# A change to a kernel

A Trainium2 kernel in raw Bass. Each change is traced through the code before it is run; then its result is given, and at the end why.

## The inputs

From the reference program:

~~~python
D_MODEL = 2048
BATCH = 1
SEQ = 256
DEPTH = 1
CHUNK = 64
N_MEM = 256
POOL_WINDOWS = (2, 4, 8, 16)
POOL_GROUPS = len(POOL_WINDOWS)
POOL_WIDTH = D_MODEL
POOL_GROUP_DIM = POOL_WIDTH // POOL_GROUPS
SSD_EXPAND = 2
SSD_INNER = SSD_EXPAND * D_MODEL
SSD_HEAD_DIM = 64
SSD_HEADS = SSD_INNER // SSD_HEAD_DIM
SSD_GROUPS = 8
SSD_STATE = 128
SSD_CONV = 4
SSD_CONV_DIM = SSD_INNER + 2 * SSD_GROUPS * SSD_STATE
N_BRANCH = 2
IN_COLS = POOL_WIDTH + SSD_INNER + SSD_CONV_DIM + SSD_HEADS + N_BRANCH * D_MODEL
X_HEADS = 4
X_HEAD_DIM = 128
X_WIDTH = X_HEADS * X_HEAD_DIM
D_FF = 5632
EPS = 1e-6
kernel_name = "hybrid_pool_ssd_macaron_sandwich_block"
~~~

The reference program's inputs, by name, type and shape:

~~~text
x: float32 [1, 256, 2048]
mem: float32 [1, 256, 2048]
ffn1_pre_g: float32 [1, 2048]
ffn1_w1: float32 [1, 2048, 5632]
ffn1_w3: float32 [1, 2048, 5632]
ffn1_w2: float32 [1, 5632, 2048]
ffn1_post_g: float32 [1, 2048]
mix_pre_g: float32 [1, 2048]
w_in: float32 [1, 2048, 16448]
b_gate: float32 [1, 4096]
pool_w: float32 [1, 4, 512, 512]
pool_scale: float32 [1, 2048]
w_pool_out: float32 [1, 2048, 2048]
conv_w: float32 [1, 4, 6144]
conv_b: float32 [1, 6144]
dt_bias: float32 [1, 64]
a_log: float32 [1, 64]
d_skip: float32 [1, 64]
ssd_norm_g: float32 [1, 4096]
w_ssd_out: float32 [1, 4096, 2048]
w_mix_out: float32 [1, 2048, 2048]
mix_post_g: float32 [1, 2048]
xattn_pre_g: float32 [1, 2048]
mem_norm_g: float32 [1, 2048]
w_q: float32 [1, 2048, 512]
w_k: float32 [1, 2048, 512]
w_v: float32 [1, 2048, 512]
w_xo: float32 [1, 512, 2048]
xattn_post_g: float32 [1, 2048]
ffn2_pre_g: float32 [1, 2048]
ffn2_w1: float32 [1, 2048, 5632]
ffn2_w3: float32 [1, 2048, 5632]
ffn2_w2: float32 [1, 5632, 2048]
ffn2_post_g: float32 [1, 2048]
~~~

## The kernel

This version passes the check below. Parts that the changes do not touch are left out, as marked.

~~~python
from contextlib import ExitStack
import concourse.bass as bass
from concourse import mybir
ALU = mybir.AluOpType
ACT = mybir.ActivationFunctionType
F32 = mybir.dt.float32
F32R = mybir.dt.float32r
BF16 = mybir.dt.bfloat16
AX = mybir.AxisListType
P = 128
RING = 4
AHEAD = 3
CK = 2
NCOL = 512
# ... lines 15 to 21 left out
def hybrid_block(nc, x, mem, ffn1_pre_g, ffn1_w1, ffn1_w3, ffn1_w2, ffn1_post_g, mix_pre_g, w_in, b_gate,
# ... lines 23 to 26 left out
    _, S, D = x.shape
# ... lines 28 to 33 left out
    T = S // P
    KD = D // P
    M = NCOL // P
    NJ = D // NCOL
    NP = DFF // NCOL
    CD = KD // CK
    CF = DFF // P // CK
# ... lines 41 to 47 stand in the diff
    def plan(name, chunks):
        start = jobs[names[-1]][1] + jobs[names[-1]][2] if names else 0
        jobs[name] = (len(names), start, chunks)
        names.append(name)
    def plan_ffn(f):
        for j in range(NP):
            plan(("gate", f, j), CD)
            plan(("up", f, j), CD)
# ... lines 56 to 113 left out
    def use(k, name):
        return areas[k].index(name) + 1
# ... lines 116 to 119 left out
    def pre_use(k, name):
        return [n for n in splits[k] if n[0][:3] == "pre"].index(name) + 1
    with ExitStack() as ctx:
        def at(name, kb, shape, dt=F32):
            return nc.alloc_sbuf_tensor_at(name, shape, dt, offset=BASE + int(kb * KB))
        raw = at("raw", 0, [P, RING, CK, NCOL])
        wh = at("wh", 16, [P, RING, CK, NCOL], F32R)
        wl = at("wl", 32, [P, RING, CK, NCOL], F32R)
        res = at("res", 48, [P, T, D])
        uh = at("uh", 64, [P, KD, S], F32R)
        ul = at("ul", 80, [P, KD, S], F32R)
        hidh = at("hidh", 96, [P, DFF // P, S], F32R)
        hidl = at("hidl", 140, [P, DFF // P, S], F32R)
        H = at("H", 140, [P, DFF // P, S])
# ... lines 134 to 143 stand in the diff
        F = at("F", 184, [P, T, D])
        mixh = at("mixh", 96, [P, KD, S], F32R)
        mixl = at("mixl", 112, [P, KD, S], F32R)
        poolh = at("poolh", 128, [P, M, S], F32R)
        pooll = at("pooll", 132, [P, M, S], F32R)
        pool_x = at("pool_x", 148, [P, M, S])
# ... lines 150 to 164 left out
        E = at("E", 140, [P, HPG, 2 * P])
# ... lines 166 to 200 left out
        V = at("V", 148, [P, T, NCOL])
# ... lines 202 to 230 left out
        J = ctx.enter_context(nc.psum_tensor("J", [P, 2, T, NCOL], F32))
        A = ctx.enter_context(nc.psum_tensor("A", [P, 2, T, NCOL], F32))
# ... lines 233 to 239 left out
        def sem(name):
            return ctx.enter_context(nc.semaphore(name))
# ... lines 242 to 245 left out
        used = sem("used")
# ... lines 247 to 250 left out
        t_moved = [sem("t_moved0"), sem("t_moved1")]
# ... lines 252 to 270 left out
        x_form_high = sem("x_form_high")
        x_form_low = sem("x_form_low")
        formed = sem("formed")
        form_high = sem("form_high")
        form_low = sem("form_low")
# ... lines 276 to 330 left out
        half_squares = sem("half_squares")
        v_moved = sem("v_moved")
        attended = sem("attended")
        o_high = sem("o_high")
        o_low = sem("o_low")
        stored = sem("stored")
# ... lines 337 to 349 stand in the diff
            return per * ((NP - 1) * f + o) + n
        def kept_count(f, blocks):
            return NP * f + 1 + blocks
        def column_two(f, which):
            return slot((which, f, 0)) == 1
# ... lines 355 to 390 left out
        def _(sp):
            chunk = [0]
            def load(src, i=None, per=0, view=None, top=False):
                c = chunk[0]
# ... lines 395 to 401 left out
                chunk[0] += 1
# ... lines 403 to 406 left out
            def load_x(k):
                xs = x[0].rearrange("(t p) d -> p t d", p=P)
                if k == 0:
                    c = slice(0, NCOL // 2)
                    sp.dma_start(res[:, :, c], xs[:, :, c]).then_inc(x_first, 16)
                elif k in (1, 2, 4, 5):
                    q = {1: 0, 2: 1, 4: 2, 5: 3}[k]
                    c = slice(q * NCOL + (NCOL // 2 if q == 0 else 0), (q + 1) * NCOL)
                    sp.dma_start(res[:, :, c], xs[:, :, c]).then_inc(x_loaded[q], 16)
            def ffn(f, w1, w3, w2, first_ahead=lambda k: None):
# ... lines 417 to 421 left out
                with sp.Fori(0, (NP - 1) // 2) as i:
                    for o in range(2):
                        chunk[0] = pair_chunk(f, o)
                        col = bass.ds(i * (2 * NCOL) + (1 + o) * NCOL, NCOL)
                        for which, k in pair_order(f):
                            load(panel((w1 if which == "gate" else w3)[0], k, col), i, 2 * PAIR, top=(k == 0))
                chunk[0] = first(("down", f, 0))
# ... lines 429 to 432 left out
                chunk[0] = end(("down", f, NJ - 1))
# ... lines 434 to 482 left out
        def _(pool):
# ... lines 484 to 522 left out
            pool.wait_ge(used, end(("down", 0, NJ - 1)))
# ... lines 524 to 531 left out
            pool.wait_ge(t_moved[1], use(1, "csT"))
# ... lines 533 to 566 left out
            pool.wait_ge(used, end(("ssd_out", NJ - 1)))
# ... lines 568 to 582 left out
        def _(pe):
            chunk = [0]
# ... lines 585 to 594 left out
            def token_chunks(name, xh, xl, ks, last_k, i=None, per=0, before=None, over=False, begin=lambda k, t: k == 0):
                o = tok(slot(name))
                for k in ks:
# ... lines 598 to 610 left out
                    for kk in range(CK):
                        for t in range(T):
                            a = xh[:, k * CK + kk, t * P:(t + 1) * P]
                            mm = nc.tensor.matmul(o[:, t], a, wl[:, r, kk], start=False,
                                                  stop=(over or k == last_k) and kk == CK - 1, skip_group_check=over)
                    mm.then_inc(used, 1)
            def last_by_half(name, xh, xl, n):
                o = tok(slot(name))
                held = [(k, take()) for k in range(n - HALVES[name], n)]
                for t in range(T):
                    for k, r in held:
                        for kk in range(CK):
# ... lines 623 to 625 left out
                            mm = nc.tensor.matmul(o[:, t], a, wl[:, r, kk], start=False, stop=(k == n - 1 and kk == CK - 1))
                        if t == T - 1:
                            mm.then_inc(used, 1)
                    if t == 0:
                        mm.then_inc(half_done, 1)
            def feature_chunks(name, xh, xl, ks, last_k, i=None, per=0, before=None):
                o = feat(slot(name))
                for k in ks:
# ... lines 634 to 636 left out
                    for kk in range(CK):
                        a, b = xh[:, k * CK + kk], xl[:, k * CK + kk]
                        for m in range(M):
# ... lines 640 to 643 left out
                            mm = nc.tensor.matmul(o[:, m], l, a, start=False,
                                                  stop=(k == last_k and kk == CK - 1), skip_group_check=True)
                    mm.then_inc(used, 1)
            def claim_area(k, name, i=None, per=1):
                n = use(k, name) - 1
                if n >= 1:
                    pe.wait_ge(t_moved[k], lin(n, i, per))
# ... lines 651 to 653 left out
            def pass_chunk(name, n, k, order, feature=False, after_first=lambda: None):
# ... lines 655 to 661 left out
                for p, which in enumerate(order):
                    if which == "low_x" and k % 2 == 0:
                        pe.wait_ge(half_low[a], pre_use(a, area_name))
                    elif which == "low_x":
                        pe.wait_ge(t_moved[a], use(a, area_name))
                    elif which == "low_w":
                        pe.wait_ge(low, c + 1)
                    xs = ul if which == "low_x" else uh
                    ws = wl if which == "low_w" else wh
                    for kk in range(CK):
                        begin = k == 0 and kk == 0 and p == 0
                        if feature:
                            for m in range(M):
                                mm = nc.tensor.matmul(feat(slot(name))[:, m], ws[:, r, kk, m * P:(m + 1) * P], xs[:, k * CK + kk],
                                                      start=(begin and m % 2 == 0), stop=False, skip_group_check=True)
                        else:
                            for t in range(T):
                                mm = nc.tensor.matmul(tok(slot(name))[:, t], xs[:, k * CK + kk, t * P:(t + 1) * P], ws[:, r, kk],
                                                      start=begin, stop=False)
                    if p == 0:
                        after_first()
                mm.then_inc(used, 1)
# ... lines 684 to 691 left out
            def turn_res(n, qs):
                for q in qs:
# ... lines 694 to 697 left out
                    claim_area(q % 2, (f"pre{n}", q))
                    turn(q % 2, res[:, :, q * NCOL:(q + 1) * NCOL])
            def turn_half(n, t, q):
                pe.wait_ge(res_ready, updated(n, t, q))
                if t == 0:
                    claim_area(q % 2, (f"pre{n}", q))
# ... lines 704 to 714 left out
            def after_halves(name, n, feature=False):
                idle = J[:, slot(name), 1, 0:P]
# ... lines 717 to 728 left out
            def pre_wait(n):
                def before(k):
                    if k % 2 == 0:
                        q = k // 2
                        pe.wait_ge(t_moved[q % 2], use(q % 2, (f"pre{n}", q)))
                return before
            def turn_rows():
                pe.wait_ge(rows_loaded, 16 * 9)
                widths = (P, 96, 96, 48)
                for n, wd in enumerate(widths):
                    tr = nc.tensor.transpose(J[:, 1, 0, sum(widths[:n]):sum(widths[:n + 1])], rows[0:wd, n, :], ident[0:wd, 0:wd])
                tr.then_inc(cols_ready, 1)
            def ffn(f):
                def turn_hidden():
                    pe.wait_ge(evacuated[slot(("up", f, 0))], moved(("up", f, NP - 1)))
                    claim_area(0, ("hidden", f, NP - 1))
                    turn(0, hid)
                def pair():
                    chunk[0] = first(("gate", f, 0))
                    claim(("gate", f, 0))
                    n = {0: 0, 1: 3}[f]
                    if f == 0:
                        pass_chunk(("gate", f, 0), n, 0, X_FIRST, after_first=lambda: turn_x_half(1))
                        turn_res(n, (1,))
                        pass_chunk(("gate", f, 0), n, 1, X_FIRST)
                        pass_chunk(("gate", f, 0), n, 2, X_FIRST)
                        turn_res(n, (2,))
                        pass_chunk(("gate", f, 0), n, 3, X_FIRST)
                        turn_res(n, (3,))
                        turn_rows()
                    else:
                        after_halves(("gate", f, 0), n)
                    token_chunks(("gate", f, 0), uh, ul, range(4, CD), CD - 1, before=pre_wait(n))
                    if f == 0:
                        pe.wait_ge(cols_ready, 4)
                    claim(("up", f, 0))
                    token_chunks(("up", f, 0), uh, ul, range(CD), CD - 1)
                def product(bank, sh, sl, th, tl, begin, end):
                    nc.tensor.matmul(bank, sl, th, start=begin, stop=False, skip_group_check=True)
                    nc.tensor.matmul(bank, sh, th, start=False, stop=False, skip_group_check=True)
                    return nc.tensor.matmul(bank, sh, tl, start=False, stop=end, skip_group_check=True)
                def seven_products(u, i, o):
                    c, per = pair_chunk(f, o) + UNIT_AT[u], 2 * PAIR
                    r1, r2, k = c % RING, (c + 1) % RING, CK * u
                    t0, t1 = slice(0, P), slice(P, S)
                    begin, end = u == 0, u == SU - 1
                    three = [(A[:, 1, 1], 1, 2), (A[:, 0, 1], 2, 1), (A[:, 1, 0], 0, 0)]
                    pe.wait_ge(high, lin(c + 1, i, per))
                    pe.wait_ge(low, lin(c + 1, i, per))
                    mm = product(A[:, 0, 0], uh[:, k, t0], ul[:, k, t0], wh[:, r1, 0], wl[:, r1, 0], begin, end)
                    if end:
                        mm.then_inc(products, 1)
                    pe.wait_ge(form_high, lin(pair_count(f, o, 2 * SU, 2 * u + 2), i, 4 * SU))
                    pe.wait_ge(form_low, lin(pair_count(f, o, 2 * SU, 2 * u + 2), i, 4 * SU))
                    for bank, xs, ws in three:
                        mm = product(bank, xf_h[:, u, xs], xf_l[:, u, xs], form_h[:, ws], form_l[:, ws], begin, end)
                        if end:
                            mm.then_inc(products, 1)
                    if u == 0:
                        for which in ("gate", "up"):
                            s = slot((which, f, 0))
                            pe.wait_ge(evacuated[s], lin(moved((which, f, 0)) + o, i, 2))
                    product(J[:, 0, 0], uh[:, k + 1, t0], ul[:, k + 1, t0], wh[:, r1, 1], wl[:, r1, 1], begin, end).then_inc(used, 1)
                    product(J[:, 0, 1], uh[:, k + 1, t1], ul[:, k + 1, t1], form_h[:, 3], form_l[:, 3], begin, end)
                    pe.wait_ge(high, lin(c + 2, i, per))
                    pe.wait_ge(low, lin(c + 2, i, per))
                    product(J[:, 1, 0], xf_h[:, u, 3], xf_l[:, u, 3], wh[:, r2, 1], wl[:, r2, 1], begin, end).then_inc(used, 1)
                def formed_pair(i, o):
                    def plain(which, ks):
                        def begin(k, t):
                            return k == SU and t == 1 and column_two(f, which)
                        token_chunks((which, f, 0), uh, ul, ks, CD - 1, i, 2 * PAIR, over=True, begin=begin)
# ... lines 801 to 814 stand in the diff
                        pe.wait_ge(down_low, f * (NP - 1) * M // CK + k + 1)
                pair()
                pe.wait_ge(x_form_high, f + 1)
                pe.wait_ge(x_form_low, f + 1)
                with pe.Fori(0, (NP - 1) // 2) as i:
                    for o in range(2):
                        formed_pair(i, o)
                chunk[0] = first(("down", f, 0))
                for j in range(NJ):
                    name = ("down", f, j)
                    claim(name)
                    before = split_wait if j == 0 else None
                    token_chunks(name, hidh, hidl, range(2), CF - 1, before=before)
# ... lines 828 to 830 left out
                    pe.wait_ge(t_moved[0], use(0, ("hidden", f, NP - 1)))
# ... lines 832 to 835 left out
                chunk[0] = end(("down", f, NJ - 1))
            pe.wait_ge(fill_ready, 1)
            fill(J[:, 1, 1, 0:P], ones, 7)
            pe.wait_ge(ident_loaded, 16)
            pe.wait_ge(first_row_loaded, 16)
            nc.tensor.transpose(J[:, 0, 0, 0:KD], rows[0:KD, 0, :], ident[0:KD, 0:KD]).then_inc(cols_ready, 1)
            turn_x_half(0)
            fill(J[:, 1, 1, 0:P], ident, 6)
# ... lines 844 to 854 left out
            o = J[0:HEADS, slot("dt"), 0, 0:S]
            wdh = wh[:, r].rearrange("p k n -> p (k n)").rearrange("p (k n) -> p k n", n=HEADS)
            wdl = wl[:, r].rearrange("p k n -> p (k n)").rearrange("p (k n) -> p k n", n=HEADS)
            for k in range(KD):
                nc.tensor.matmul(o, wdh[:, k], ul[:, k], start=(k == 0), stop=False)
                nc.tensor.matmul(o, wdh[:, k], uh[:, k], start=False, stop=False)
                mm = nc.tensor.matmul(o, wdl[:, k], uh[:, k], start=False, stop=(k == KD - 1))
            mm.then_inc(used, 1)
# ... lines 863 to 891 left out
            with pe.Fori(0, NJ) as j:
                chunk[0] = first(("gate_a", 0))
# ... lines 894 to 897 left out
            chunk[0] = first("C0")
            token_job("C0")
            def cb(half, pair):
                pe.wait_ge(bc_silu, 2 * half + 2)
                claim_area(1, ("cb", 2 * half + pair))
                for q in range(2):
                    m = 2 * pair + q
                    nc.tensor.matmul(A[:, 1, q, 0:S], bT[:, m, 0:P], cT[:, m, :], start=True, stop=True)
                    mm = nc.tensor.matmul(A[:, 1, q, S:S + P], bT[:, m, P:S], cT[:, m, P:S], start=True, stop=True)
                mm.then_inc(t_ready[1], 1)
# ... lines 908 to 914 left out
            def ssd(i=None):
                pe.wait_ge(w_ready, lin(GROUPS, i, 1) if i is None else i)
                pe.wait_ge(xdt_ready, lin(GROUPS, i, 1) if i is None else i)
                pe.wait_ge(t_moved[0], use(0, ("mid", GROUPS - 1)) - 1 if i is None else lin(use(0, ("mid", 0)) - 3, i, 2))
                nc.tensor.matmul(A[:, 0, 0], mid[:], Xrem[:], start=True, stop=True).then_inc(t_ready[0], 1)
                pe.wait_ge(t_moved[1], use(1, ("Y", GROUPS - 1)) - 1 if i is None else lin(use(1, ("Y", 0)) - 2, i, 1))
                for h in range(HPG):
                    c = slice(h * HEAD_DIM, (h + 1) * HEAD_DIM)
                    nc.tensor.matmul(A[:, 1, 0, c], E[:, h, 0:P], Xdt[:, 0, c], start=True, stop=True)
                    mm = nc.tensor.matmul(A[:, 1, 1, c], E[:, h, P:2 * P], Xdt[:, 1, c], start=True, stop=True)
                mm.then_inc(t_ready[1], 1)
            def turn_x(i=None):
                pe.wait_ge(xc_silu, GROUPS if i is None else i)
                n = use(0, ("xT", 0)) - 1
                pe.wait_ge(t_moved[0], n + 2 * (GROUPS - 1) if i is None else lin(n - 2, i, 2))
# ... lines 930 to 973 left out
            for j in range(NJ):
# ... lines 975 to 977 left out
                for k in range(CD):
                    if j == 0 and k == 3:
                        turn_merged(NJ - 1)
                    if j == 0 and k == CD - 2:
                        pe.wait_ge(t_moved[0], use(0, ("merged", NJ - 1)))
# ... lines 983 to 996 left out
            for t in range(T):
                claim_area(t, f"score{t}")
                for h in range(X_HEADS):
                    mm = nc.tensor.matmul(area(t)[:, h], qT[:, h, t * P:(t + 1) * P], kT[:, h], start=True, stop=True)
                mm.then_inc(t_ready[t], 1)
# ... lines 1002 to 1011 left out
            for mt in range(T):
                pe.wait_ge(t_moved[mt], use(mt, f"probT{mt}"))
            for mt in range(T):
                pe.wait_ge(v_moved, mt + 1)
                for h in range(X_HEADS):
                    mm = nc.tensor.matmul(feat(slot("attend"))[:, h], V[:, mt, h * P:(h + 1) * P], probT[:, mt, h],
                                          start=(mt == 0 and h % 2 == 0), stop=(mt == T - 1), skip_group_check=True)
                    if mt == T - 1 and h % 2 == 1:
                        mm.then_inc(attended, 1)
            for j in range(NJ):
# ... lines 1022 to 1025 left out
                if j == 0:
# ... lines 1027 to 1035 left out
                    for kk in range(CK):
                        for t in range(T):
                            mm = nc.tensor.matmul(o[:, t], ol[:, kk, t * P:(t + 1) * P], wh[:, r, kk], start=False, stop=False)
                    mm.then_inc(used, 1)
# ... lines 1040 to 1047 left out
        def _(act):
# ... lines 1049 to 1051 left out
            def split(c, i=None, per=0, kks=slice(0, CK)):
                r = c % RING
                act.wait_ge(loaded[r], lin(16 * (c // RING + 1), i, 16 * per // RING))
                if i is not None or c >= RING:
                    act.wait_ge(used, lin(c - RING + 1, i, per))
                nc.scalar.activation(wh[:, r, kks], raw[:, r, kks], ACT.Copy).then_inc(high, 1)
# ... lines 1058 to 1066 left out
            def done(i=None, per=0):
                act.wait_ge(used, lin(at_chunk[0], i, per))
            def first_split(r):
                act.wait_ge(loaded[r], 16)
                nc.scalar.activation(wh[:, r], raw[:, r], ACT.Copy).then_inc(high, 1)
# ... lines 1072 to 1087 left out
            def last_squares(name, factor):
# ... lines 1089 to 1093 left out
                for t in range(T):
                    if t == 0:
                        act.wait_ge(half_done, half(name))
                    else:
                        act.wait_ge(used, end(name))
# ... lines 1099 to 1107 left out
            def split_area(k, name, gain, dst):
                act.wait_ge(t_ready[k], use(k, name))
                area_high(k, gain, dst, range(M))
            def area_high(k, gain, dst, ms):
                for m in ms:
                    a = nc.scalar.activation(dst[:, m], area(k)[:, m], ACT.Copy, scale=cols[:, gain + m:gain + m + 1])
                    if m % 2 == 1:
                        a.then_inc(t_high[k], 1)
            def pre_high(n, q):
                split_area(q % 2, (f"pre{n}", q), G_COL[f"pre{n}"] + q * M, uh[:, q * M:(q + 1) * M])
# ... lines 1118 to 1151 left out
            def ffn(f):
                c0 = first(("gate", f, 0))
                gate, up = ("gate", f, 0), ("up", f, 0)
                def silu(gates):
                    for t in range(T):
                        a = nc.scalar.activation(hid[:, t], gates[:, t], ACT.Silu, scale=sr_u[:, t:t + 1])
                    a.then_inc(evacuated[slot(gate)], 1)
                def keep_hidden(i, o):
                    act.wait_ge(hid_loaded, lin(256 * pair_count(f, o, 1, 1), i, 512))
                    for t in range(T):
                        a = nc.scalar.activation(in_blocks(H[:, bass.ds(i * (2 * M) + o * M, M), t * P:(t + 1) * P]), hraw_blocks(t), ACT.Copy)
                    a.then_inc(hid_kept, 1)
                def last_high():
                    act.wait_ge(t_ready[0], use(0, ("hidden", f, NP - 1)))
                    nc.scalar.activation(hidh[:, (NP - 1) * M:NP * M], area(0), ACT.Copy).then_inc(t_high[0], 1)
                def down_split(n):
                    act.wait_ge(hid_kept, kept_count(f, n * CK // M + 1))
                    nc.scalar.activation(hidh[:, n * CK:(n + 1) * CK], H[:, n * CK:(n + 1) * CK], ACT.Copy).then_inc(down_high, 1)
                def pair():
                    to(c0 + CD)
                    act.wait_ge(normed, {0: 1, 1: 4}[f])
                    act.sem_inc(hid_kept, 1)
                    to(c0 + CD + 3)
                    act.wait_ge(x_formed, 4 * (f + 1))
                    nc.scalar.activation(xf_h[:], xf[:], ACT.Copy).then_inc(x_form_high, 1)
                    to(c0 + 2 * CD - AHEAD)
                def form_split(u, h, i, o):
                    act.wait_ge(formed, lin(pair_count(f, o, 3 * SU, 3 * u + (1, 3)[h]), i, 6 * SU))
                    nc.scalar.activation(form_h[:, 2 * h:2 * h + 2], form[:, 2 * h:2 * h + 2], ACT.Copy).then_inc(form_high, 1)
                def formed_unit(u, i, o, between=lambda: None):
                    c, per = pair_chunk(f, o) + UNIT_AT[u], 2 * PAIR
                    form_split(u, 0, i, o)
                    split(c, i, per)
                    between()
                    form_split(u, 1, i, o)
                    split(c + 1, i, per, slice(1, CK))
                def formed_pair(i, o):
                    c, per = pair_chunk(f, o), 2 * PAIR
                    def last_silu():
                        act.wait_ge(used, lin(c - PAIR + GATE_END, i, per))
                        silu(tok(slot(gate)))
                    formed_unit(0, i, o, last_silu)
# ... lines 1194 to 1204 stand in the diff
                    for o in range(2):
                        formed_pair(i, o)
                d0 = first(("down", f, 0))
                at_chunk[0] = d0 - AHEAD
                advance()
                act.wait_ge(used, d0 - PAIR + GATE_END)
                silu(tok(slot(gate)))
# ... lines 1212 to 1225 left out
                for j in range(NJ - 1):
# ... lines 1227 to 1230 left out
                    else:
                        act.wait_ge(evacuated[slot(("up", f, 0))], moved(("up", f, NP - 1)))
# ... lines 1233 to 1240 left out
            def tokens_out(name, dst, i=None, per=0):
                n = f_number(name)
                act.wait_ge(used, lin(end(name), i, per))
                if n >= 1 or i is not None:
                    act.wait_ge(f_turned, lin(n, i, 1))
                for t in range(T):
                    a = nc.scalar.activation(dst[:, t], tok(slot(name))[:, t], ACT.Copy, scale=sr_u[:, t:t + 1])
# ... lines 1248 to 1262 left out
            act.wait_ge(t_moved[1], use(1, "dt"))
# ... lines 1264 to 1269 left out
            def pool_high(g):
                act.wait_ge(pooled_ready, g + 1)
                if g >= 1:
                    act.wait_ge(used, end(f"pw{g - 1}"))
                nc.scalar.activation(poolh[:], win_a[:], ACT.Copy).then_inc(pooled_high, 1)
            def pool_mixed(g):
                to(end(f"pw{g}"))
                done()
                for m in range(M):
                    c = PS_COL + g * M + m
                    a = nc.scalar.activation(mixh[:, g * M + m], feat(slot(f"pw{g}"))[:, m], ACT.Copy, scale=cols[:, c:c + 1])
# ... lines 1281 to 1334 left out
            def finish_z(g0, i=None):
                act.wait_ge(used, lin(end(("z", g0)), i, 2 * CD))
# ... lines 1337 to 1343 left out
            def x_copy(g0, i=None):
                act.wait_ge(t_ready[0], lin(use(0, ("xT", g0)), i, 2))
                nc.scalar.activation(X[:], A[:, 0], ACT.Copy).then_inc(t_moved[0], 1)
# ... lines 1347 to 1409 left out
            for j in range(NJ):
# ... lines 1411 to 1417 left out
                else:
                    to(nxt + 3)
                    act.wait_ge(t_ready[0], use(0, ("merged", j)))
                    nc.scalar.activation(uh[:, j * M:(j + 1) * M], area(0), ACT.Copy).then_inc(t_high[0], 1)
# ... lines 1422 to 1446 left out
            nc.scalar.activation(k_raw[:], tok(slot("k")), ACT.Copy).then_inc(evacuated[slot("k")], 1)
# ... lines 1448 to 1456 left out
            nc.scalar.activation(qT[:], feat(slot("q")), ACT.Copy).then_inc(evacuated[slot("q")], 1)
# ... lines 1458 to 1467 left out
            for mt in range(T):
                act.wait_ge(t_ready[mt], use(mt, f"probT{mt}"))
                nc.scalar.activation(probT[:, mt], area(mt), ACT.Copy).then_inc(t_moved[mt], 1)
            to(end("v"))
            act.wait_ge(half_done, half("v"))
            nc.scalar.activation(V[:, 0], tok(slot("v"))[:, 0], ACT.Copy).then_inc(v_moved, 1)
            done()
            nc.scalar.activation(V[:, 1], tok(slot("v"))[:, 1], ACT.Copy).then_inc(v_moved, 1)
            act.wait_ge(v_moved, T)
            act.sem_inc(evacuated[slot("v")], 1)
            for b in range(2):
                act.wait_ge(attended, b + 1)
                nc.scalar.activation(oh[:, 2 * b:2 * b + 2], feat(slot("attend"))[:, 2 * b:2 * b + 2], ACT.Copy).then_inc(o_high, 1)
# ... lines 1481 to 1493 left out
        def _(dve):
# ... lines 1495 to 1501 left out
            def split(c, i=None, per=0, kks=slice(0, CK)):
                r = c % RING
                dve.wait_ge(high, lin(c + 1, i, per))
                nc.vector.tensor_tensor(wl[:, r, kks], raw[:, r, kks], wh[:, r, kks].bitcast(F32), ALU.subtract).then_inc(low, 1)
# ... lines 1506 to 1514 left out
            def done(i=None, per=0):
                dve.wait_ge(used, lin(at_chunk[0], i, per))
            def first_split(r):
                dve.wait_ge(high, r + 1)
                nc.vector.tensor_tensor(wl[:, r], raw[:, r], wh[:, r].bitcast(F32), ALU.subtract).then_inc(low, 1)
# ... lines 1520 to 1615 left out
            def low_area(k, name, gain, hi, dst, ms):
                for m in ms:
                    if m % 2 == 0:
                        dve.wait_ge(t_high[k], high_use(k, name) - 1 + m // 2)
                    l = nc.vector.scalar_tensor_tensor(out=dst[:, m], in0=area(k)[:, m], scalar=cols[:, gain + m:gain + m + 1],
                                                       in1=hi[:, m].bitcast(F32), op0=ALU.mult, op1=ALU.subtract)
                    if m == 1:
                        l.then_inc(half_low[k], 1)
                    elif m == M - 1:
                        l.then_inc(t_moved[k], 1)
            def pre_low(n, q, ms=range(M)):
                low_area(q % 2, (f"pre{n}", q), G_COL[f"pre{n}"] + q * M, uh[:, q * M:(q + 1) * M], ul[:, q * M:(q + 1) * M], ms)
# ... lines 1628 to 1632 left out
            def pre_norm_behind(n, first_splits=lambda r: None):
# ... lines 1634 to 1646 left out
                if n == 0:
                    dve.wait_ge(cols_ready, 3)
                    nc.vector.tensor_copy(cols[:, KD:], J[:, 1, 0, KD:368]).then_inc(cols_ready, 1)
# ... lines 1650 to 1663 left out
                tr.then_inc(done, 1)
            def ffn(f):
                c0 = first(("gate", f, 0))
                gate, up = ("gate", f, 0), ("up", f, 0)
                def x_forms():
                    def step_of(ins, n):
# ... lines 1670 to 1676 stand in the diff
                    a11, a12 = xv[:, :, 0, 0:P], xv[:, :, 1, 0:P]
                    a21, a22 = xv[:, :, 0, P:S], xv[:, :, 1, P:S]
                    nc.vector.tensor_tensor(xf[:, :, 2], a11, a21, ALU.subtract)
                    step_of(nc.vector.tensor_tensor(xf[:, :, 0], a21, a22, ALU.add), 2)
                    step_of(nc.vector.tensor_tensor(xf[:, :, 1], xf[:, :, 0], a11, ALU.subtract), 3)
                    step_of(nc.vector.tensor_tensor(xf[:, :, 3], a12, xf[:, :, 1], ALU.subtract), 4)
                    dve.wait_ge(x_form_high, f + 1)
                    nc.vector.tensor_tensor(xf_l[:], xf[:], xf_h[:].bitcast(F32), ALU.subtract).then_inc(x_form_low, 1)
                    dve.wait_ge(x_form_low, f + 1)
                def gate_product(ups):
                    for t in range(T):
                        h = nc.vector.scalar_tensor_tensor(out=hid[:, t], in0=ups[:, t], scalar=sr_u[:, t:t + 1],
                                                           in1=hid[:, t], op0=ALU.mult, op1=ALU.mult)
                    h.then_inc(evacuated[slot(up)], 1)
                def last_low():
                    dve.wait_ge(t_high[0], high_use(0, ("hidden", f, NP - 1)))
                    sl = slice((NP - 1) * M, NP * M)
                    nc.vector.tensor_tensor(hidl[:, sl], area(0), hidh[:, sl].bitcast(F32), ALU.subtract).then_inc(t_moved[0], 1)
                def down_split(n):
                    dve.wait_ge(down_high, f * (NP - 1) * M // CK + n + 1)
                    sl = slice(n * CK, (n + 1) * CK)
                    nc.vector.tensor_tensor(hidl[:, sl], H[:, sl], hidh[:, sl].bitcast(F32), ALU.subtract).then_inc(down_low, 1)
                def weight_forms(u, i, o):
                    c, per = pair_chunk(f, o) + UNIT_AT[u], 2 * PAIR
                    r1, r2 = c % RING, (c + 1) % RING
                    for n, r in ((0, r1), (1, r2)):
                        dve.wait_ge(loaded[r], lin(16 * ((c + n) // RING + 1), i, 16 * per // RING))
                    def step_of(ins, n):
                        ins.then_inc(formed, 1)
                        dve.wait_ge(formed, lin(pair_count(f, o, 3 * SU, 3 * u + n), i, 6 * SU))
                    upper_rows = raw[:, r1:r2 + 1, 0] if r1 < r2 else raw[:, r1::r2 - r1, 0]
                    step_of(nc.vector.tensor_tensor(form[:, 0:2], raw[:, r2], upper_rows, ALU.subtract), 1)
                    step_of(nc.vector.tensor_tensor(form[:, 2], raw[:, r2, 1], form[:, 0], ALU.subtract), 2)
                    step_of(nc.vector.tensor_tensor(form[:, 3], raw[:, r1, 1], form[:, 2], ALU.subtract), 3)
                def form_split(u, h, i, o):
                    dve.wait_ge(form_high, lin(pair_count(f, o, 2 * SU, 2 * u + h + 1), i, 4 * SU))
                    sl = slice(2 * h, 2 * h + 2)
                    nc.vector.tensor_tensor(form_l[:, sl], form[:, sl], form_h[:, sl].bitcast(F32), ALU.subtract).then_inc(form_low, 1)
                def sums(i, o):
                    flat = A[:].rearrange("p s t n -> p (s t) n")
                    dve.wait_ge(products, lin(pair_count(f, o, 4, 2), i, 8))
# ... lines 1718 to 1724 stand in the diff
                    dve.wait_ge(seeded, lin(pair_count(f, o, 5, 2), i, 10))
                    nc.vector.tensor_tensor(form[:, 3], flat[:, 2], form[:, 1], ALU.add).then_inc(seeded, 1)
                def add_sums(which, n, i, o):
                    dve.wait_ge(seeded, lin(pair_count(f, o, 5, n - 1), i, 10))
                    s = slot((which, f, 0))
                    nc.vector.tensor_tensor(J[:, s], J[:, s], form[:, 2 * s:2 * s + 2], ALU.add).then_inc(seeded, 1)
                def formed_unit(u, i, o):
                    c, per = pair_chunk(f, o) + UNIT_AT[u], 2 * PAIR
                    weight_forms(u, i, o)
                    form_split(u, 0, i, o)
                    split(c, i, per)
                    form_split(u, 1, i, o)
                    split(c + 1, i, per, slice(1, CK))
# ... lines 1738 to 1744 stand in the diff
                    gate_product(tok(slot(up)))
                    split(c + 3, i, per)
# ... lines 1747 to 1766 stand in the diff
                to(c0 + 2 * CD - AHEAD)
                with dve.Fori(0, (NP - 1) // 2) as i:
                    for o in range(2):
                        formed_pair(i, o)
                d0 = first(("down", f, 0))
                at_chunk[0] = d0 - AHEAD
# ... lines 1773 to 1780 left out
                dve.wait_ge(evacuated[slot(gate)], moved(("gate", f, NP - 1)))
                gate_product(tok(slot(up)))
# ... lines 1783 to 1794 left out
            nc.vector.tensor_copy(cols[:, 0:KD], J[:, 0, 0, 0:KD]).then_inc(cols_ready, 1)
# ... lines 1796 to 1800 left out
            def pool_window(g):
# ... lines 1802 to 1816 left out
                nc.vector.tensor_tensor(win_a[:], win_b[:], pool_x[:], ALU.subtract).then_inc(pooled_ready, 1)
            def pool_low(g):
                dve.wait_ge(pooled_high, g + 1)
                nc.vector.tensor_tensor(pooll[:], win_a[:], poolh[:].bitcast(F32), ALU.subtract).then_inc(pooled_low, 1)
            def pool_mixed(g):
                to(end(f"pw{g}"))
                dve.wait_ge(pw_high, g + 1)
                for m in range(M):
                    c = PS_COL + g * M + m
                    l = nc.vector.scalar_tensor_tensor(out=mixl[:, g * M + m], in0=feat(slot(f"pw{g}"))[:, m],
                                                       scalar=cols[:, c:c + 1], in1=mixh[:, g * M + m].bitcast(F32),
                                                       op0=ALU.mult, op1=ALU.subtract)
# ... lines 1829 to 1858 left out
            dve.wait_ge(t_ready[0], use(0, "rbc"))
            nc.vector.tensor_copy(rbc[:], A[:, 0, 0, 0:S]).then_inc(t_moved[0], 1)
            to(end("pin0"))
            turn_tokens("pin0", f_raw)
            dve.wait_ge(t_moved[0], use(0, "rbc"))
# ... lines 1864 to 1866 left out
            nc.vector.tensor_tensor(dt_rows[:], J[0:HEADS, slot("dt"), 0, 0:S], rbc[0:HEADS], ALU.mult).then_inc(evacuated[slot("dt")], 1)
            to(end("dt") + 2)
            dve.wait_ge(mix_loaded, 64)
            dve.wait_ge(t_ready[1], use(1, "dt"))
            dtr, ab, ex, lg = (dtw[:, n:n + T] for n in (DTR, AB, EX, LG))
            dtv, av = (small[:, n:n + T] for n in (DTV, AV))
            nc.vector.tensor_tensor(dtr, A[:, 1, 0, 0:T * HEADS].rearrange("p (t h) -> p t h", t=T),
                                    dtb_bc[:].unsqueeze(1).to_broadcast([P, T, HEADS]), ALU.add).then_inc(t_moved[1], 1)
# ... lines 1875 to 1894 left out
            dve.wait_ge(t_ready[1], use(1, "cs"))
            link(nc.vector.tensor_copy(small[:, REM], A[:, 1, 1, 0:HEADS]))
            nc.vector.tensor_copy(small[:, CS:CS + T], A[:, 1, 0, 0:T * HEADS].rearrange("p (t h) -> p t h", t=T)).then_inc(t_moved[1], 1)
            for g in range(3):
                to(end(f"pin{g + 1}"))
                turn_tokens(f"pin{g + 1}", f_raw)
                if g == 0:
                    dve.wait_ge(t_ready[1], use(1, "csT"))
                    nc.vector.tensor_copy(cst[:], A[:, 1, 0, 0:P]).then_inc(t_moved[1], 1)
# ... lines 1904 to 1941 left out
            def cb_masked(half, pair):
                dve.wait_ge(t_ready[1], use(1, ("cb", 2 * half + pair)))
# ... lines 1944 to 1948 left out
                l.then_inc(t_moved[1], 1)
# ... lines 1950 to 1953 left out
            dve.wait_ge(t_moved[1], use(1, ("cb", 1)))
# ... lines 1955 to 1961 left out
            def finish_gate(g0, i=None):
                dve.wait_ge(t_ready[1], lin(use(1, ("Y", g0)), i, 1))
                nc.vector.tensor_tensor(yb[:], A[:, 1], yb[:], ALU.add).then_inc(t_moved[1], 1)
                dve.wait_ge(t_ready[0], lin(use(0, ("mid", g0)), i, 2))
                h_sl = slice(g0 * HPG, (g0 + 1) * HPG) if i is None else bass.ds(i * HPG + g0 * HPG, HPG)
                nc.vector.tensor_tensor(by_head(carried[:]), by_head(A[:, 0, 0]),
                                        small[:, AV + 1, h_sl].unsqueeze(2).to_broadcast([P, HPG, HEAD_DIM]),
                                        ALU.mult).then_inc(t_moved[0], 1)
                dve.wait_ge(t_moved[1], lin(use(1, ("Y", g0)), i, 1))
                dve.wait_ge(t_moved[0], lin(use(0, ("mid", g0)), i, 2))
# ... lines 1972 to 1993 left out
            def scale_x(g0, i=None):
                dve.wait_ge(t_moved[0], lin(use(0, ("xT", g0)), i, 2))
# ... lines 1996 to 2002 left out
            def group(i=None):
# ... lines 2004 to 2008 left out
                def subtract(hs):
# ... lines 2010 to 2034 left out
                subtract(range(HPG // 2, HPG)).then_inc(seg_ready, 1)
# ... lines 2036 to 2102 left out
            def merged_low(j):
                dve.wait_ge(t_high[0], high_use(0, ("merged", j)))
                nc.vector.tensor_tensor(ul[:, j * M:(j + 1) * M], area(0), uh[:, j * M:(j + 1) * M].bitcast(F32),
                                        ALU.subtract).then_inc(t_moved[0], 1)
# ... lines 2107 to 2167 left out
            for t in range(T):
                n = slice(t * X_HEADS, (t + 1) * X_HEADS)
                dve.wait_ge(t_ready[t], use(t, f"score{t}"))
                link(nc.vector.tensor_reduce(smax[:, 0, n], area(t), AX.X, ALU.max))
                nc.vector.tensor_scalar(smax[:, 1, n], smax[:, 0, n], sr_q[:, t:t + 1], -1.0, ALU.mult, ALU.mult).then_inc(max_ready, 1)
            for t in range(T):
# ... lines 2174 to 2177 left out
                dve.sem_inc(t_moved[t], 1)
# ... lines 2179 to 2222 left out
~~~

## The check

Each version is built for the chip and then run in the instruction-level simulator with its race detector on. The run must end, and the outputs must be finite and agree with the reference within bounds. A version can fail by a data race, a semaphore race, a deadlock, NaN or inf, wrong values, a read of memory that it has not written, or a refusal by the build. The simulator fills memory that was never written with NaN and refuses most reads of bytes that still belong to an earlier tile.

## Change 1, to the kernel above

~~~diff
--- before.py
+++ after.py
@@ -41,7 +41,7 @@
     CI = INNER // P // CK
     CX = NCOL // P // CK
     WG = HPG * HEAD_DIM
-    SU = 2
+    SU = 3
     assert T == 2 and WG == NCOL and HPG == 8 and NP % 2 == 1 and (2 * CF) % RING == 0
     jobs = {}
     names = []
@@ -134,10 +134,10 @@
         form_h = at("form_h", 96, [P, 4, NCOL], F32R)
         form_l = at("form_l", 104, [P, 4, NCOL], F32R)
         form = at("form", 128, [P, 4, NCOL])
-        xf_h = at("xf_h", 136, [P, SU, 4, P], F32R)
-        xf_l = at("xf_l", 188, [P, SU, 4, P], F32R)
+        xf_h = at("xf_h", 112, [P, SU, 4, P], F32R)
+        xf_l = at("xf_l", 118, [P, SU, 4, P], F32R)
         xv = at("xv", 128, [P, SU, CK, S])
-        xf = at("xf", 132, [P, SU, 4, P])
+        xf = at("xf", 134, [P, SU, 4, P])
         hid = at("hid", 184, [P, T, NCOL])
         turned = at("turned", 192, [P, M, M, T, 32])
         hraw = at("hraw", 196, [P, M, S])
@@ -337,13 +337,13 @@
         def lin(static, i, per):
             return static if i is None else i * per + static
         PAIR = 2 * CD
-        UNIT_AT = (0, 7)
+        UNIT_AT = (0, 5, 9)
         def pair_order(f):
             columns = sorted(("gate", "up"), key=lambda w: slot((w, f, 0)))
-            return ([(w, 0) for w in columns] + [("gate", k) for k in (2, 3, 4, 5, 6)] + [(w, 1) for w in columns]
-                    + [("up", k) for k in (2, 3, 4)] + [("gate", 7)] + [("up", k) for k in (5, 6, 7)])
-        UP_HELD = 12
-        GATE_END = 13
+            return ([(w, 0) for w in columns] + [("gate", k) for k in (3, 4, 5)] + [(w, 1) for w in columns]
+                    + [("gate", 6), ("up", 3)] + [(w, 2) for w in columns] + [("up", 4), ("up", 5), ("gate", 7), ("up", 6), ("up", 7)])
+        UP_HELD = 13
+        GATE_END = 14
         def pair_chunk(f, o):
             return first(("gate", f, 0)) + PAIR * (1 + o)
         def pair_count(f, o, per, n):
@@ -801,14 +801,18 @@
                     c = pair_chunk(f, o)
                     seven_products(0, i, o)
                     chunk[0] = c + 2
-                    plain("gate", range(2, 7))
+                    plain("gate", range(3, 6))
                     seven_products(1, i, o)
                     chunk[0] = c + UNIT_AT[1] + 2
-                    plain("up", range(2, 5))
+                    plain("gate", range(6, 7))
+                    plain("up", range(3, 4))
+                    seven_products(2, i, o)
+                    chunk[0] = c + UNIT_AT[2] + 2
+                    plain("up", range(4, 6))
                     pe.wait_ge(seeded, lin(pair_count(f, o, 5, 4), i, 10))
                     plain("gate", range(7, 8))
                     pe.wait_ge(seeded, lin(pair_count(f, o, 5, 5), i, 10))
-                    plain("up", range(5, 8))
+                    plain("up", range(6, 8))
                 def split_wait(k):
                     if k < (NP - 1) * M // CK:
                         pe.wait_ge(down_high, f * (NP - 1) * M // CK + k + 1)
@@ -1194,11 +1198,14 @@
                     for n in range(2, UNIT_AT[1]):
                         split(c + n, i, per)
                     formed_unit(1, i, o)
+                    for n in range(UNIT_AT[1] + 2, UNIT_AT[2]):
+                        split(c + n, i, per)
+                    formed_unit(2, i, o)
                     act.wait_ge(form_low, lin(pair_count(f, o, 2 * SU, 2 * SU), i, 4 * SU))
                     act.wait_ge(products, lin(pair_count(f, o, 4, 1), i, 8))
                     nc.scalar.activation(form[:, 0], A[:, 0, 0], ACT.Copy).then_inc(product_kept, 1)
                     keep_hidden(i, o)
-                    for n in range(UNIT_AT[1] + 2, PAIR):
+                    for n in range(UNIT_AT[2] + 2, PAIR):
                         split(c + n, i, per)
                 pair()
                 with act.Fori(0, (NP - 1) // 2) as i:
@@ -1670,7 +1677,8 @@
                         ins.then_inc(x_formed, 1)
                         dve.wait_ge(x_formed, 4 * f + n)
                     n = {0: 0, 1: 3}[f]
-                    dve.wait_ge(t_moved[0], use(0, (f"pre{n}", 0)))
+                    for a in range(T):
+                        dve.wait_ge(t_moved[a], use(a, (f"pre{n}", a)))
                     k = CK * SU
                     both = [x[:, 0:k].bitcast(F32).rearrange("p (u k) s -> p u k s", u=SU) for x in (uh, ul)]
                     step_of(nc.vector.tensor_tensor(xv[:], both[0], both[1], ALU.add), 1)
@@ -1718,7 +1726,7 @@
                     dve.wait_ge(product_kept, lin(pair_count(f, o, 1, 1), i, 2))
                     dve.wait_ge(form_low, lin(pair_count(f, o, 2 * SU, 2 * SU), i, 4 * SU))
                     nc.vector.tensor_tensor(form[:, 3], flat[:, 3], form[:, 0], ALU.add).then_inc(seeded, 1)
-                    split(pair_chunk(f, o) + UNIT_AT[1] + 3, i, 2 * PAIR)
+                    split(pair_chunk(f, o) + UNIT_AT[2] + 3, i, 2 * PAIR)
                     dve.wait_ge(products, lin(pair_count(f, o, 4, 4), i, 8))
                     dve.wait_ge(seeded, lin(pair_count(f, o, 5, 1), i, 10))
                     nc.vector.tensor_tensor(form[:, 1:3], flat[:, 1:3], form[:, 3].unsqueeze(1).to_broadcast([P, 2, NCOL]), ALU.add).then_inc(seeded, 1)
@@ -1738,7 +1746,7 @@
                     split(c + 2, i, per)
                 def formed_pair(i, o):
                     c, per = pair_chunk(f, o), 2 * PAIR
-                    b = UNIT_AT[1]
+                    b = UNIT_AT[2]
                     formed_unit(0, i, o)
                     dve.wait_ge(used, lin(c, i, per))
                     dve.wait_ge(evacuated[slot(gate)], lin(moved(gate) + o, i, 2))
@@ -1747,20 +1755,22 @@
                     dve.wait_ge(evacuated[slot(up)], lin(moved(up) + o, i, 2))
                     dve.wait_ge(hid_kept, lin(kept_count(f, o), i, 2))
                     turn_blocks(turned, hid, turned_ready)
-                    for n in range(4, b):
+                    for n in range(4, UNIT_AT[1]):
                         split(c + n, i, per)
                     dve.wait_ge(form_low, lin(pair_count(f, o, 2 * SU, 2), i, 4 * SU))
                     formed_unit(1, i, o)
+                    for n in range(UNIT_AT[1] + 3, b):
+                        split(c + n, i, per)
+                    dve.wait_ge(form_low, lin(pair_count(f, o, 2 * SU, 4), i, 4 * SU))
+                    formed_unit(2, i, o)
                     sums(i, o)
                     split(c + b + 4, i, per)
                     dve.wait_ge(used, lin(c + b + 2, i, per))
                     add_sums("gate", 4, i, o)
                     split(c + b + 5, i, per)
-                    split(c + b + 6, i, per)
-                    split(c + b + 7, i, per)
                     dve.wait_ge(used, lin(c + UP_HELD, i, per))
                     add_sums("up", 5, i, o)
-                    split(c + b + 8, i, per)
+                    split(c + b + 6, i, per)
                     dve.wait_ge(seeded, lin(pair_count(f, o, 5, 5), i, 10))
                 to(c0 + CD + 1)
                 x_forms()
~~~

### Trace

1. The hunks in order.
 - `SU` goes 2→3, which feeds every `form_*`, `formed` and `xf` count.
 - `xf_h` moves to 112 KB, `xf_l` to 118 and `xf` to 134; `xv` grows.
 - `UNIT_AT` becomes (0, 5, 9), with a new `pair_order`, `UP_HELD` 13 and `GATE_END` 14.
 - PE's `formed_pair` gains a third `seven_products` and new plain ranges.
 - ACT's `formed_pair` gains splits and a third unit.
 - `x_forms` waits on both `t_moved` areas.
 - `sums` now splits `UNIT_AT[2] + 3`.
 - DVE's `formed_pair` gains a third unit and a reshuffled tail.

2. Space. With SU=3, `xf_h`, `xf_l`, `xf` and `xv` are each 3·4·128·4 = 6 KB. That puts `form_h` at 96..104, `form_l` at 104..112, `xf_h` at 112..118, `xf_l` at 118..124, `form` at 128..136, `xv` at 128..134 and `xf` at 134..140. `xf` overlaps `form[:, 3]` (134..136). Is `xf` dead before the first `form` write? `x_forms` ends in `dve.wait_ge(x_form_low, f + 1)`, and the low form follows `x_form_high`, so both readers have finished. Closed. Tiles in the left-out lines that might sit at 112..124 cannot be checked.

3. `hidh` spans 96..140, and `down_split(8..11)` now lands on `xf_h`. ACT waits `used >= d0 - PAIR + GATE_END`, that is 14 chunks into the last pair. The last unit covers chunks 9 and 10, so its reads are over by then. The exact position of the `down_split` calls is left out, but split 0 already hits `form_h`, whose last reads sit in the same unit.

4. Order of chunks in a pair: 0,1 unit 0; 2,3,4 gate 3,4,5; 5,6 unit 1; 7 gate 6; 8 up 3; 9,10 unit 2; 11,12 up 4,5; 13 gate 7; 14,15 up 6,7. That is 16 = PAIR. The PE ranges match: chunk c+2 runs `range(3, 6)`, c+7 gate 6, c+8 up 3, c+11 up 4,5. Gate ends at count 14. Up is held after count 13. `begin` needs k == SU = 3 for the second column, and both columns start plain work at 3. The constants agree.

5. `x_forms` reads `uh[:, 0:6]`. Blocks 0..3 come from pre q0 (area 0) and 4..5 from q1 (area 1). The new loop waits `use(a, (f"pre{n}", a))` for both areas. This read is covered.

6. Raw slots. For c a multiple of 4, unit 0 uses r 0,1, unit 1 uses 1,2 and unit 2 uses 1,2. `upper_rows` covers r1<r2, and its stepped form covers 3,0. `form` before unit 1 waits `form_low` 2, and before unit 2 waits 4; both ACT and DVE reads of `form` are then over. Good for `form`.

7. DVE splits: unit 0 gives 0,1,2; 3 and then 4; unit 1 gives 5,6,7; `range(8, 9)` gives 8; unit 2 gives 9,10,11; `sums` gives 12; then 13, 14, 15. Each appears once. ACT: 0,1; 2..4; 5,6; 7,8; 9,10; 11..15. Also once each.

8. Can the tail deadlock? DVE's split(c+11) needs `high` c+12, which ACT gives after `products` 1, `form_low` 6 and `keep_hidden`. PE's first product signal in unit 2 needs only `high`/`low` c+10. `add_sums("gate")` waits `used` c+11, reached at the end of unit 2. `add_sums("up")` waits c+13, and PE needs `low` c+13 for that, given by the split in `sums`. PE then waits `seeded` 4 and 5. ACT's split(c+15) needs `used` c+12. No cycle.

9. Who protects `form_h` and `form_l` from being overwritten while PE still reads them? ACT's `form_split` waits only `formed`, and DVE's waits only `form_high`. Within a pair the protection must therefore come from the ring wait in ACT's `split`: `act.wait_ge(used, lin(c - RING + 1, i, per))`.
 - Unit 1 against unit 0: ACT's split(c+4) has waited `used` c+1. That increment sits on the J[:, 0, 0] product, after the three products reading `form_h[:, 0..2]`. So writing `form_h[:, 0:2]` is ordered. Then split(c+5) waits c+2, after the read of `form_h[:, 3]`, before `form_split(1, 1)`. Ordered, with nothing to spare at a distance of 5.
 - Next pair's unit 0 against unit 2: split(c+15) waited `used` c+12, beyond c+11. Ordered.
 - Unit 2 against unit 1: the distance is 4. The last split before `form_split(2, 0)` is split(c+8), waiting `used` c+5. Count c+5 means only that gate chunk 5 (index 4) is finished. Unit 1's first increment is c+6, after its reads of `form_h[:, 1]`, `[:, 2]`, `[:, 0]`.

10. Does another path supply `used` c+6 before that write? `form_split(2, 0)` waits `formed` for 3·2+1 = 7. DVE raises it after `form_low` 4, `high` c+9 through split(c+8), and `loaded` for c+9 and c+10. `form_low` 4 is what unit 1 on PE needs to start, and says nothing of its reads. `high` c+9 carries only `used` c+5. The load's own wait is in left-out lines. Raw is read only by ACT and DVE, and ACT's `split` takes `loaded` and then a separate `used` wait for the same ring distance, which would be redundant if the load already waited on `used`. So the printed lines show no path to PE's unit 1.

11. Concrete case, first trip: PE has `used` = c+5 and is in unit 1, doing `product(bank, ..., form_h[:, ws], form_l[:, ws])` with ws = 1, 2, 0. ACT has passed split(c+8), and writes `form_h[:, 0:2]` for unit 2. DVE then writes `form_l[:, 0:2]` on `form_high`. Neither write is ordered after the PE reads, and the engines run independently, as the Trainium skill's architecture page states. The old layout (0, 7) had split(c+6) waiting c+3, beyond c+2, so the gap is new with spacing 9 − 5.

12. `form_split(2, 1)` follows split(c+9), waiting `used` c+6, while `form_h[:, 3]` of unit 1 is read after c+6 and before c+7. This is the same fault a second time.

13. Weighing: counts, coverage of the weights, sums and progress hold. The fault is write-after-read on `form_h`/`form_l` between units 1 and 2, present in every pair; a race detector would be expected to report it before any wrong value matters. The remaining doubt is the unseen wait inside `load`. Forecast: a data race.

Verdict before the run: it fails with a data race (chance of passing: 14 in 100).

### Result

The version failed with a data race.

~~~text
RaceCondition: Single-core race (core 0)
WRITE(form_h_58) without proper synchronization with prior op READ(form_h_58) which is PE instruction #307, but this WRITE is only synchronized with PE instructions through #299.
Prior Instruction I-3467 :  PE Matmult out=[dt.float32@A_set+512:[[2048, 128], [1, 512]]] in=[dt.float32r@form_h_58_set+512:[[2048, 128], [1, 512]], dt.float32r@xf_h_61_set+768:[[1536, 128], [1, 128]]] start_tensor_calc=False stop_tensor_calc=False tile_size=(128, 128) tile_position=(0, 0) 
Current Instruction I-12086 : ACT Activation wait:S[formed]>=R[Activation_tmp_12083] out=[dt.float32r@form_h_58_set:[[2048, 128], [1, 1024]]] in=[dt.float32@form_60_set:[[2048, 128], [1, 1024]], 0, 1, 0] func=ActivationFunctionType.Copy  update:S[form_high]++1
  Fil
~~~

## Trying a fix

Steps 9 to 12 found it: PE #307 reads `form_h[:, 1]` (+512) with `xf_h[:, 1, 2]` (+768), unit 1; ACT's 1024-wide write is `form_split(2, 0)`, synchronised only through #299. `UNIT_AT` spacing 4 exposed it. ACT must count c+6, then c+7 for the second half.

~~~diff
--- before.py
+++ after.py
@@ -1181,4 +1181,6 @@
                     to(c0 + 2 * CD - AHEAD)
                 def form_split(u, h, i, o):
+                    if u >= 1:
+                        act.wait_ge(used, lin(pair_chunk(f, o) + UNIT_AT[u - 1] + 1 + h, i, 2 * PAIR))
                     act.wait_ge(formed, lin(pair_count(f, o, 3 * SU, 3 * u + (1, 3)[h]), i, 6 * SU))
                     nc.scalar.activation(form_h[:, 2 * h:2 * h + 2], form[:, 2 * h:2 * h + 2], ACT.Copy).then_inc(form_high, 1)
~~~

Unit 1 raises `used` to c+6 after its reads of blocks 0 to 2 and to c+7 after block 3, so both `form_h` writes become ordered, and `form_l` follows through `form_high`. The splits through c+6 and unit 1's form splits, which PE needs for those counts, are all issued earlier, so no cycle appears. The remaining risk is a hidden second fault: the unseen load waits, tiles at 112 to 124 KB, or the left-out `down_split` calls. Chance of passing: 77 in 100.

The patched version passed the check.

The run confirms the ordering on `used`; nothing was run on a chip. It is a cure: c+6 and c+7 are the first counts after unit 1's reads. For unit 1 the new waits add nothing, because splits c+4 and c+5 already waited for c+1 and c+2. ACT gives up starting unit 2's first half before PE has raised `used` to c+6, and the second half before c+7. No run tested the second half's wait alone. The next pair's unit 0 keeps its ring cover.

## Why change 1 failed

`form_split` has no wait for PE of its own, so here unit 2's writes are ordered after PE only as far as the waits that ACT and DVE passed earlier reach. In the kernel before the change, `UNIT_AT = (0, 7)` made split(c+6) wait for c+3, past unit 0's c+2. The rule is that a write must be ordered after the other engine's reads: the Trainium skill's overview says that engines run in parallel and synchronize only through semaphores. A chip could overwrite the operands too. Not run.

The trace in hindsight. The forecast was right, with the right cause. Steps 9 to 11 decided it: c+5 awaited, c+6 needed. Three steps contain a false statement. The first is step 3, "`down_split(8..11)` now lands on `xf_h`". At 2 KB per split, 112..118 KB is splits 8 to 10; split 11 lands on `xf_l`. The step's conclusion stands. Step 10 says that `form_low` 4 is what unit 1 on PE needs to start: the product into `A[:, 0, 0]` comes before that wait, and only the products after it need it. That count still says nothing of PE's reads. Step 11 also misstates the order "ws = 1, 2, 0": the loop unpacks `bank, xs, ws`, so 1, 2, 0 are the values of `xs`, and `ws` runs 2, 1, 0. All three reads still come before c+6, so its case holds.

Step 10 rested partly on a guess about the left-out wait in `load`; the message settles that nothing there orders PE's unit 1. Steps 2 and 3 left open the tiles not printed and where `down_split` is called. The patched version keeps that layout and passed, so the check found no fault there.

Step 12's second fault, `form_h[:, 3]` read after c+6, is not named by the message but follows from the code. The patched version orders that write too, by waiting for c+7 before `form_split(2, 1)`.

To carry over. When units that share a scratch tile are placed closer together, and only a ring wait of `c - RING + 1` protects the tile, recompute for each adjacent pair whether the last wait before the overwrite reaches the earlier unit's increment that follows its reads. Here spacing 5 was enough and spacing 4 was not.
